# A change to a kernel

A Trainium2 kernel in raw Bass. Each change is traced through the code before it is run; then its result is given, and at the end why.

## The inputs

From the reference program:

~~~python
D_MODEL = 2048
BATCH = 1
SEQ = 512
DEPTH = 2
N_MIXERS = 2
ROPE_THETA = 500000.0
NORM_EPS = 1e-6
BLOCK = 128
POS_OFFSET_MAX = 1024
NEG_INF = -1e30
MLA_HEADS = 16
MLA_Q_RANK = 512
MLA_KV_RANK = 512
MLA_NOPE = 128
MLA_ROPE = 64
MLA_V = 128
MLA_WIDTH = MLA_HEADS * MLA_V
MLA_IN = MLA_Q_RANK + MLA_KV_RANK + MLA_ROPE + MLA_WIDTH
SWA_Q_HEADS = 32
SWA_KV_HEADS = 4
SWA_GROUP = SWA_Q_HEADS // SWA_KV_HEADS
SWA_HEAD_DIM = 64
SWA_WINDOW = 128
SWA_ROPE_DIM = SWA_HEAD_DIM // 4
SWA_WIDTH = SWA_Q_HEADS * SWA_HEAD_DIM
SWA_KV_WIDTH = SWA_KV_HEADS * SWA_HEAD_DIM
SWA_IN = SWA_WIDTH + 2 * SWA_KV_WIDTH + SWA_WIDTH
N_MLA = (DEPTH + 1) // 2
N_SWA = DEPTH // 2
DEPTH_2 = 1
CHUNK = 64
D_MIX = D_MODEL
SB_WIDTH = D_MIX // 2
LRU_WIDTH = D_MIX - SB_WIDTH
SB_HEAD_DIM = 128
SB_HEADS = SB_WIDTH // SB_HEAD_DIM
LRU_BLOCKS = 8
LRU_BLOCK_DIM = LRU_WIDTH // LRU_BLOCKS
CONV_WIDTH = 4
LRU_C = 8.0
Q_BLOCK = 128
EPS = 1e-6
D_IN = 4 * SB_WIDTH + 2 * LRU_WIDTH
def setup_inputs(seed=0):
    out = dict(first_inputs(seed))
    for name, value in second_inputs(seed + 1).items():
        if name != "x":
            out[name + "_2"] = value
    return out
def setup_inputs(seed=0):
    import zlib
    import numpy as np
    out = dict(_drawn_inputs(seed))
    spreads = {}
    factors = {'layer_norm': 3.785,
     'mla_q_norm': 8.0,
     'mla_kv_norm': 7.579,
     'swa_sinks': 6.419,
     'norm_gain_2': 5.326,
     'q_norm_gain_2': 8.0,
     'k_norm_gain_2': 8.0,
     'conv_b_2': 9.647,
     'lru_b_a_2': 64.0,
     'lru_b_x_2': 64.0}
    for name, (base, spread) in spreads.items():
        noise = np.random.default_rng([zlib.crc32(name.encode()), seed]).standard_normal(out[name].shape)
        drawn = base * np.exp(spread * noise) if base else spread * noise
        out[name] = __import__('jax').numpy.asarray(drawn.astype(out[name].dtype))
    for name, factor in factors.items():
        out[name] = (out[name] * factor).astype(out[name].dtype)
    return out
~~~

## The kernel

This version passes the check below. Parts that the changes do not touch are left out, as marked.

~~~python
from contextlib import ExitStack
import numpy as np
import concourse.bass as bass
from concourse import mybir
from concourse.alu_op_type import AluOpType as ALU
F32 = mybir.dt.float32
F32R = mybir.dt.float32r
I32 = mybir.dt.int32
ACT = mybir.ActivationFunctionType
AX = mybir.AxisListType
P = 128
S = 512
D = 2048
KC = D // P
NB = S // P
EPS = 1e-6
NEG = -1e30
THETA = 500000.0
H1, R1, NOPE, ROPE1, V1 = 16, 512, 128, 64, 128
RC = R1 // P
# ... lines 21 to 27 left out
H3, HD3, CONV = 8, 128, 4
SCALE3 = float(HD3) ** -0.5
LRU_C = 8.0
RAW, SPLIT, PIECES = 2, 8, 4
PIECE = 512
Q32 = 32
QUADS = P // Q32
SYNC_BANDS, SCALAR_BANDS = ((0, 1), (2, 3))
GATHER = 2 * 7 * P
SLOTS = 10 * Q32
SLOT_OF = [0, 4, 7, 9]
PAIR_SLOTS = 2 * 7 * Q32
TURN_PIECES = ((0, 0, 2), (0, 2, 2), (1, 1, 1), (1, 2, 2), (2, 2, 2), (3, 3, 1))
# ... lines 41 to 47 stand in the diff
    at = 0
    for name, n in sizes:
        table[name] = slice(at, at + n)
# ... lines 51 to 57 left out
NPARAM = columns(PARAM, [("g1", KC), ("g2", KC), ("gf", KC), ("g3", KC), ("gq", RC), ("gkv", RC), ("gq3", 1),
                         ("gk3", 1), ("conv_w", CONV * H3), ("conv_b", H3), ("b_a", H3), ("b_x", H3), ("lam", H3)])
LAYERS = 3
OUTPUTS = ("out1", "out2", "out3")
LAST = KC // 2 - 1
BEFORE = {1: ("mla", H1, 0), 2: ("swa", PAIRS, 1), 3: ("stick", H3, 5)}
# ... lines 64 to 69 stand in the diff
    "load": {
        "A": ("hi0 hi1 hi2 hi3 hi4 hi5 hi6 hi7 hi8 hi9 hi10 hi11 hi12 hi13 hi14 hi15 sq0 sq1 sq2 sq3 sq4 sq5 sq6 "
              "sq7 sq8 sq9 sq10 sq11 sq12 sq13 sq14 sq15").split(),
# ... lines 73 to 76 left out
    "in": {
        "T": "norm norms fold norm_tok".split(),
        "A": ("root hi0 sq0 hi1 sq1 hi2 sq2 table rope_sin hi3 sq3 hi4 sq4 rope_cos hi5 sq5 hi6 sq6 hi7 sq7 k_low "
# ... lines 80 to 155 left out
        for phase, (bodies, _, _) in PHASES.items():
# ... lines 157 to 160 left out
        engine, name = step.split(".")
# ... lines 162 to 165 left out
        self.eng, self.me, self.sems, self.steps = eng, me, sems, steps
        self.names, self.count, self.skipped, self.name = [], 0, 0, None
    def body(self, phase, i):
        self.skipped += len(self.names) - self.count
        self.name, self.i, self.count = phase, i, 0
        self.names = self.steps.table.get(phase, {}).get(self.me, [])
        assert isinstance(i, int) or not self.skipped or not self.names, (phase, self.me)
    def at(self, step, body=None, phase=None):
        return (self.sems[step[0]],
                self.steps.value(phase or self.name, step, self.i if body is None else body))
# ... lines 176 to 180 left out
        self.count, self.skipped = done, 0
        return self.sems[self.me], up
def lin(const, per, i):
    return const + i * per if per and not (isinstance(i, int) and i == 0) else const
def first_pieces(phases):
    at, found = 0, []
    for name, (_, units, tiles) in PHASES.items():
# ... lines 188 to 192 left out
class Tile:
    def __init__(self, phase, i, k=0, odd=None):
        at = 0
        for name, (_, units, tiles) in PHASES.items():
# ... lines 197 to 199 left out
        self.phase, self.i, self.k = phase, i, k
        self.per, self.at = PHASES[phase][2], at + k
        if PHASES[phase][1] == 1:
            self.per = 0
        self.slot = self.at % RAW
# ... lines 205 to 212 left out
        if self.phase in OUTPUTS and not (isinstance(self.i, int) and self.i == 0) or self.at < 2:
# ... lines 214 to 222 left out
        for first in reversed(FIRST_OUTPUT_PIECES):
# ... lines 224 to 227 left out
    def count(self, p):
        return lin(self.base() + self.order(p) + 1, PIECES * self.per, self.i)
    def used(self, p):
        return lin(self.base() + self.turn(p) + 1, PIECES * self.per, self.i)
# ... lines 232 to 235 left out
        if self.phase in OUTPUTS and isinstance(self.i, int) and self.i == 1:
            return self.base() + PIECES * (self.k + 1)
        if self.phase in OUTPUTS and not (isinstance(self.i, int) and self.i == 0):
            return lin(self.base() + 2 * PIECES - 1 + self.k - SPLIT, PIECES * self.per, self.i)
        if self.phase in ("kv", "stick") and self.k == 0 and (self.per == 0 or isinstance(self.i, int) and self.i == 0):
# ... lines 241 to 246 left out
def constants():
# ... lines 248 to 251 left out
    half = ROPE1 // 2
# ... lines 253 to 272 left out
    first = np.where(kk <= q, 0, NEG)
    band = np.where((kk > q) & (kk - P <= q), 0, NEG)
    c[:, CONST["band"]] = np.concatenate([first, band, band], 1)
# ... lines 276 to 280 left out
def build(nc, x, positions, sinks, params, consts, w, out):
    steps = Steps(STEPS)
    x_dram = nc.dram_tensor("x_feature_major", (KC, P, S), F32).ap()
    y_dram = nc.dram_tensor("y_feature_major", (KC, P, S), F32).ap()
    PT_STEP = 3 * P
# ... lines 286 to 291 stand in the diff
            y_whole = sb("y_whole", [P, KC, S], F32, scope)
        act_lo, act_hi = sb("act_lo", [P, KC, S], F32R), sb("act_hi", [P, KC, S], F32R)
        raw = sb("raw", [P, RAW, PIECES * PIECE])
        w_hi, w_lo = sb("w_hi", [P, SPLIT, PIECE], F32R), sb("w_lo", [P, SPLIT, PIECE], F32R)
# ... lines 296 to 298 left out
        with ExitStack() as scope:
            q_stack_b = sb("q_stack_b", [P, S], F32R, scope)
        acc = sb("acc", [P, S])
        square = sb("square", [P, 2, S])
        root = sb("root", [P, S])
        with ExitStack() as scope:
            xT = sb("xT", [P, KC, S], F32, scope)
            sb("between", [P, NB, D], F32, scope)
            out_tok = sb("out_tok", [P, 2, NB, P], F32, scope)
# ... lines 308 to 313 stand in the diff
            y_out = sb("y_out", [P, 2, S], F32, scope)
            rstd_kv = sb("rstd_kv", [P, S], F32, scope)
            kr_hi, kr_lo = sb("kr_hi", [P, S], F32R, scope), sb("kr_lo", [P, S], F32R, scope)
# ... lines 317 to 320 left out
            with ExitStack() as early:
                angle, early_b = sb("angle", [P, S], F32, early), sb("early_b", [P, S], F32, early)
# ... lines 323 to 325 left out
            gate, th = square[:, 0, :], root
            scaled_table, acc_q, acc_kv = prob[:, 0:S], acc, prob[:, S:2 * S]
# ... lines 328 to 354 left out
        with ExitStack() as scope:
# ... lines 356 to 364 left out
            with ExitStack() as late:
                y_lru = sb("y_lru", [P, H3 - 1, S], F32, late)
# ... lines 367 to 371 left out
            d_y = sb("d_y", [P, 2, S], F32, scope)
# ... lines 373 to 377 left out
        pp = [ctx.enter_context(nc.psum_tensor(f"pp{i}", [P, S], F32)) for i in range(2)]
        ps = [ctx.enter_context(nc.psum_tensor(f"ps{i}", [P, S], F32)) for i in range(3)]
        pt = [ctx.enter_context(nc.psum_tensor(f"pt{i}", [P, S], F32)) for i in range(2)]
        po = ctx.enter_context(nc.psum_tensor("po", [P, S], F32))
        def sem(name):
            return ctx.enter_context(nc.semaphore(name))
        sems = {e: sem(f"{n}_steps") for e, n in zip(ENGINES, ("tensor", "scalar", "vector", "gpsimd", "scalar_side", "vector_side"))}
        s_raw = [sem(f"raw{i}") for i in range(RAW)]
        s_ukv = sem("raw_ukv")
        s_hi, s_lo, s_used = sem("pieces_hi"), sem("pieces_lo"), sem("pieces_used")
        s_lru, s_ylru, s_dcon, s_pos, s_scon, s_par, s_const, s_spill, s_ystore, s_xfirst, s_out = (
            sem(n) for n in ("lru_weights", "y_lru_stored", "d_const", "pos", "s_const", "params", "const", "x_spilled", "y_stored", "x_first", "out"))
        s_xload = [sem(f"x_loaded{n}") for n in range(2)]
        s_yhi, s_yhi_g, s_ylo_g, s_ylo_v = sem("y_hi"), sem("y_hi_gpsimd"), sem("y_lo_gpsimd"), sem("y_lo_vector")
        s_turned = [sem(f"gathered_half{half}") for half in range(2)]
        s_values = [sem(f"values_half{half}") for half in range(2)]
# ... lines 394 to 399 stand in the diff
        def sc(name):
            s = CONST[name]
            return s_con[:, s.start - NCON:s.stop - NCON]
        def g(name, n):
            return par[:, PARAM[name].start + n:PARAM[name].start + n + 1]
        last_y = y_whole[:, KC - 1, :]
# ... lines 406 to 409 left out
        def up_parts(tile):
            r = raw[:, tile.slot, :]
# ... lines 412 to 416 left out
        def weight_dmas(tile):
            i, k = tile.i, tile.k
            dst = raw[:, tile.slot, :]
            if tile.phase == "mla" and k == 1:
# ... lines 421 to 423 left out
                first, second = up_parts(tile)
# ... lines 425 to 443 left out
        def load_piece(eng, tile, p):
            piece = slice(p * PIECE, (p + 1) * PIECE)
            eng.dma_start(raw[:, tile.slot, piece], w["mla_w_in_first"][tile.k, :, piece]).then_inc(s_first[tile.k][p], 16)
# ... lines 447 to 451 left out
        def raw_piece(tile, p):
            r = raw[:, tile.slot, :]
            if tile.phase == "mla" and tile.k == 1:
                first, second = up_parts(tile)
# ... lines 456 to 460 left out
            if tile.phase == "out3":
# ... lines 462 to 467 left out
        def hi(q, tile, p):
# ... lines 469 to 476 left out
            dst = split(w_hi, tile, p)
            if stacked(tile, p):
                dst = dst[:, :, 0:ROPE1]
            q.eng.activation(dst, raw_piece(tile, p), ACT.Copy).then_inc(s_hi, tile.ups(p))
        def lo(q, tile, p):
            q.eng.wait_ge(s_hi, tile.count(p))
            dst, high = split(w_lo, tile, p), split(w_hi, tile, p).bitcast(F32)
            if stacked(tile, p):
                dst, high = split(w_hi, tile, p)[:, :, ROPE1:P], high[:, :, 0:ROPE1]
# ... lines 486 to 488 left out
        def multiply_stacked(q, tile, p, psum, a_hi, a_lo, chunk, start, stop):
            q.eng.wait_ge(s_lo, tile.count(p))
            s = tile.piece_slot(p)
            for n in range(PIECE // P):
                both = w_hi[:, s, n * P:(n + 1) * P]
                q.eng.matmul(psum[:, :], both, a_hi[:, chunk + n, :], start=start and n == 0, stop=False, skip_group_check=True)
                last = q.eng.matmul(psum[0:ROPE1, :], both[:, 0:ROPE1], a_lo[:, chunk + n, :], start=False,
                                    stop=stop and n == PIECE // P - 1, skip_group_check=True)
            last.then_inc(s_used, 1)
        def multiply(q, tile, p, psum, a_hi, a_lo, chunk, start, stop, before=lambda chunk: None,
# ... lines 499 to 501 left out
            for n in chunks:
# ... lines 503 to 507 left out
                last = q.eng.matmul(psum[:, :], wl, ah, start=False, stop=stop and n == PIECE // P - 1)
            if chunks[-1] == PIECE // P - 1 and counted:
                last.then_inc(s_used, tile.ups(p) * counted)
        def multiply_tile(q, tile, psum, before=lambda chunk: None):
# ... lines 512 to 520 left out
        def products(q, psum, a, b, start, stop):
            q.eng.matmul(psum, a[0], b[0], start=start, stop=False)
            q.eng.matmul(psum, a[0], b[1], start=False, stop=False)
            return q.eng.matmul(psum, a[1], b[0], start=False, stop=stop)
        def loop(eng, a, b, step=1):
# ... lines 526 to 536 left out
            q = Program(eng, "S", sems, steps)
# ... lines 538 to 578 left out
        def store_y(q, phase, body, tile_at, step="V.y"):
            q.eng.wait_ge(*q.at(step, body=body, phase=phase))
            q.eng.dma_start(y_dram[tile_at], (y_out if phase == "mla" else s_y)[:, 0, :]).then_inc(s_ystore, 16)
        def load_y(q, n, part):
            attention, units, last = BEFORE[n]
# ... lines 584 to 588 left out
        def attention_dmas(q, phase, n):
            units, tiles = PHASES[phase][1:]
# ... lines 591 to 596 left out
            def unit(i, store, odd=None, turned=True):
                for k in range(tiles):
                    load_tile(q.eng, Tile(phase, i, k, odd))
                    if k == 0 and turned:
                        gather(i - 1)
                if store and phase == "mla":
                    store_y(q, phase, i - 1, i - 2)
                elif store:
                    store_y(q, phase, i - 1, i - 3, "V.y_prev")
# ... lines 606 to 629 left out
        def stick_dmas(q):
            units = PHASES["stick"][1]
            def lru_weights(i):
                if not (isinstance(i, int) and i == 0):
                    q.eng.wait_ge(*q.at("V.w_lo", body=i - 1, phase="stick"))
                for n, name in enumerate(("lru_w_a_2", "lru_w_x_2")):
                    q.eng.dma_start(d_w[:, n, :], w[name][bass.ds(i, 1)].rearrange("o i j -> (o i) j")).then_inc(s_lru, 16)
            def store(i, attention, lru):
                if attention:
                    q.eng.wait_ge(*q.at("V.y", body=i, phase="stick"))
                    q.eng.dma_start(y_dram[i - 1 + H3], d_y[:, 0, :]).then_inc(s_ystore, 16)
                if lru:
                    q.eng.wait_ge(*q.at("V.y_lru", body=i, phase="stick"))
                    q.eng.dma_start(y_dram[i], d_y[:, 1, :]).then_inc(s_ylru, 16)
            def unit(i, attention, lru):
                first = isinstance(i, int) and i == 0
                if not first:
                    for k in range(2):
                        load_tile(q.eng, Tile("stick", i, k))
                lru_weights(i)
                if not first:
                    store(i - 1, attention, lru)
                for k in range(2, 6):
                    if k == 3 and not first:
                        q.eng.wait_ge(*q.at("V.v_turned", body=i - 1, phase="stick"))
                        gather_dmas(q, P, range(QUADS), s_values)
                    if k == 5 and not first:
                        q.eng.wait_ge(*q.at("V.turned", body=i, phase="stick"))
                        gather_dmas(q, SLOTS, SYNC_BANDS)
                    load_tile(q.eng, Tile("stick", i, k))
# ... lines 660 to 663 left out
            load_tile(q.eng, Tile("out3", 0, 0))
            q.eng.wait_ge(*q.at("V.y_lru", body=units - 1, phase="stick"))
            q.eng.wait_ge(s_ylru, 16 * (H3 - 1))
            q.eng.dma_start(y_lru[:, 0:H3 - 1, :], y_dram[0:H3 - 1].rearrange("c p s -> p c s")).then_inc(s_yload[0], 16)
            store(units - 1, True, False)
            load_tile(q.eng, Tile("out3", 0, 1))
            load_y(q, 3, 2)
        def output_dmas(q, n, after):
# ... lines 672 to 676 left out
            if n > 1:
                q.eng.wait_ge(s_spill, 16 * 4 * (n - 1))
            def old_x(a, b):
                return x_chunks(a, b) if n == 1 else x_dram[a:b].rearrange("c p s -> p c s")
# ... lines 681 to 693 stand in the diff
                unit(i)
# ... lines 695 to 709 stand in the diff
            load_x(q.eng, 1)
            def x_hi(chunks):
                for j in chunks:
                    x_arrived(q, j)
                    copy_hi(q, act_hi[:, j, :], xT[:, j, :], f"hi{j}", g("g1", j))
            q.eng.wait_ge(*q.at("G.zero"))
            q.eng.activation(square[:, 1, 0:1], acc[:, 0:1], ACT.Copy)
            q.eng.wait_ge(s_par, 16)
            x_hi((0,))
            for part in range(4):
                hi(q, Tile("in", 0, 0), part)
                x_hi(range(4 * part if part else 1, 4 * part + 4))
                hi(q, Tile("in", 0, 1), part)
# ... lines 723 to 726 left out
        def squared(q, j):
            q.eng.wait_ge(*q.at(f"V.lo{j}"))
            q.eng.activation(xT[:, j, :], xT[:, j, :], ACT.Square).then_inc(*q.did(f"sq{j}"))
        def load_V(q):
            q.body("load", 0)
            def x_lo(chunks):
                for j in chunks:
                    q.eng.wait_ge(*q.at(f"A.hi{j}"))
                    q.eng.scalar_tensor_tensor(act_lo[:, j, :], xT[:, j, :], g("g1", j), act_hi[:, j, :].bitcast(F32),
                                               ALU.mult, ALU.subtract).then_inc(*q.did(f"lo{j}"))
# ... lines 737 to 1152 left out
        def mla_V(q, i, proj, attn, nxt, odd):
# ... lines 1154 to 1193 left out
            def turned_lo(b):
# ... lines 1195 to 1255 left out
        def pipelined(q, body, phase, after, lookahead=True):
            units = PHASES[phase][1]
# ... lines 1258 to 1271 left out
        def in_pairs(q, body, *after):
            def unit(i, odd, nxt, attn=True):
                body(q, i, True, attn, *((nxt,) if after else ()), odd)
# ... lines 1275 to 1286 left out
        def y_hi(q, n, chunks):
            for j in chunks:
                if j == KC - 1:
                    attention, units, _ = BEFORE[n]
                    q.eng.wait_ge(*q.at("V.y", phase=attention, body=units))
                elif n == LAYERS and j < H3:
                    if j == 0:
                        q.eng.wait_ge(s_yload[0], 16 * n)
                    if j % 4 == 0:
                        q.eng.wait_ge(s_used, Tile("stick", H3 - 1, GS).used(j // 4))
                elif j % 4 == 0 or n == LAYERS and j == Y_WHOLE_GPSIMD.stop:
                    q.eng.wait_ge(s_yload[j // 4], 16 * (n if j // 4 != 1 else min(n, 2)))
                if n == LAYERS and j in Y_WHOLE_GPSIMD:
                    q.eng.tensor_copy(act_hi[:, j, :], y_chunk(n, j)).then_inc(s_yhi_g, 1)
                else:
                    q.eng.activation(act_hi[:, j, :], y_chunk(n, j), ACT.Copy).then_inc(s_yhi, 1)
        def y_lo(q, n, chunks):
            for j in chunks:
                if n == LAYERS and j in Y_WHOLE_GPSIMD:
                    q.eng.wait_ge(s_yhi_g, Y_WHOLE_GPSIMD.index(j) + 1)
                else:
                    earlier = len(Y_WHOLE_GPSIMD) if n == LAYERS and j >= Y_WHOLE_GPSIMD.stop else 0
# ... lines 1309 to 1314 stand in the diff
                q.eng.wait_ge(s_ylo_g, before + Y_GPSIMD[n].index(j) + 1)
            else:
                by_vector = [m for m in range(KC) if m not in Y_GPSIMD[n]]
                q.eng.wait_ge(s_ylo_v, KC * (n - 1) - before + by_vector.index(j) + 1)
        def early_output(q, n, a, b, chunks=range(PIECE // P), counted=1):
            for m in range(a, b):
                p, k = divmod(m, 2)
                multiply(q, Tile(f"out{n}", 0, k), p, pp[k], act_hi, act_lo, 4 * p, p == 0, p == PIECES - 1,
                         (lambda j: y_split(q, n, j)) if k == 0 else lambda j: None, chunks, counted if m == b - 1 else 1)
        def output_bank(i, k):
            return ps[2 * k] if isinstance(i, int) and i == 1 else pp[k]
        def by_turns(q, phase, i, before, a=0):
            for m in range(a, 2 * PIECES):
                p, k = divmod(m, 2)
# ... lines 1329 to 1334 stand in the diff
                q.body(phase, i)
                by_turns(q, phase, i, lambda k: q.eng.wait_ge(*q.at(f"V.x{k}", i - 1)), a)
            q.body(phase, 0)
            if n == LAYERS:
                multiply(q, Tile(phase, 1, 0), 0, output_bank(1, 0), act_hi, act_lo, 0, True, False, counted=0)
                early_output(q, n, EARLY, 2 * PIECES, range(3, PIECE // P), 2)
                unit(1, 1)
# ... lines 1342 to 1351 stand in the diff
                q.body(phase, i)
                for m in range(1 if n == LAYERS and isinstance(i, int) and i == 0 else 0, 2 * PIECES):
                    p, k = divmod(m, 2)
                    hi(q, Tile(phase, i + 1, k), p)
# ... lines 1356 to 1361 stand in the diff
                side.body("angles2", 0)
                for name, table, arg in (("cos", s_cos, s_y[:, 0, :]), ("sin", s_sin, s_y[:, 1, :])):
                    q.eng.wait_ge(*side.at("W.r1"))
                    q.eng.activation(table[:, :], arg, ACT.Sin).then_inc(*side.did(name))
            with loop(q.eng, 2 if n == 1 else 1, LAST) as i:
                unit(i)
        def squares_A(q, n, i, k):
            last = not isinstance(i, int) or i < LAST
            src = xT[:, bass.ds(i * 2 + k, 1), :].rearrange("p o s -> p (o s)")
            q.eng.wait_ge(*q.at(f"V.x{k}"))
            if not (isinstance(i, int) and i == 0):
                step = f"G.sum{'_f' * (n == 2)}{k}"
                q.eng.wait_ge(*(q.at(step, i - 1) if last else q.at(step, LAST - 1, f"out{n}")))
            q.eng.activation(square[:, k, :], src, ACT.Square).then_inc(*q.did(f"sq{k}"))
            if n == 2:
# ... lines 1377 to 1386 stand in the diff
                        x_V(q, n, i, k)
                    if not last and not (n == LAYERS and first and m == 0):
                        lo(q, Tile(phase, i + 1, k), p)
            side = Program(q.eng, "W", sems, steps)
            def angles2_V():
# ... lines 1392 to 1396 left out
                angles_V(side, s_pos_f[:, :], c("freq", 1), s_y[:, 0, :], s_y[:, 1, :], root[:, :])
            unit(0)
# ... lines 1399 to 1410 stand in the diff
            old = xT[:, bass.ds(i * 2 + k, 1), :].rearrange("p o s -> p (o s)")
            if n == 3:
                q.eng.scalar_tensor_tensor(old, old, par[:, bass.ds(PARAM["gf"].start + i * 2 + k, 1)],
# ... lines 1414 to 1422 stand in the diff
                return
            q.body(f"out{n}", 0)
            squares_G(q, n, 0)
            with loop(q.eng, 1, LAST) as i:
                q.body(f"out{n}", i)
                squares_G(q, n, i)
        def squares_G(q, n, i):
            last = not isinstance(i, int) or i < LAST
            for k in range(2):
                for f, into, src in (("", acc[:, :], square), ("_f", acc_b, square_f))[:n]:
                    q.eng.wait_ge(*q.at(f"A.sq{f}{k}"))
                    if isinstance(i, int) and i == 0 and k == 0:
                        q.eng.tensor_copy(into, src[:, k, :]).then_inc(*q.did(f"sum{f}0"))
                    else:
                        if k:
                            q.eng.wait_ge(*q.at(f"G.sum{f}0"))
                        else:
                            q.eng.wait_ge(*(q.at(f"G.sum{f}1", i - 1) if last else q.at(f"G.sum{f}1", LAST - 1, f"out{n}")))
                        q.eng.tensor_tensor(into, into, src[:, k, :], ALU.add).then_inc(*q.did(f"sum{f}{k}"))
        def gain(n, j):
            return g("g2", j) if n == 1 else gains[:, j:j + 1]
        def last_unit_T(q, n):
            by_turns(q, f"out{n}", LAST, lambda k: q.eng.wait_ge(*q.at(f"V.x{k}", LAST - 1, f"out{n}")))
        def last_unit_A(q, n, after):
            def chunks(part):
                q.eng.wait_ge(s_used, Tile(f"out{n}", LAST, 1).used(part))
                for j in range(4 * part, 4 * part + 4):
                    if j == 14:
                        q.eng.wait_ge(*q.at("V.x0"))
                    if j == 15:
                        q.eng.wait_ge(*q.at("V.x1"))
# ... lines 1454 to 1493 left out
        def kv_T(q):
# ... lines 1495 to 1506 left out
            for n, (t_, v) in enumerate(DUP):
# ... lines 1508 to 1510 left out
                for m, psum in enumerate(pt):
                    d = s_dup[:, (2 * m + v) * P:(2 * m + v + 1) * P]
                    q.eng.matmul(psum[:, :], d, s_q_a[:, :] if t_ == 0 else s_pT_hi[:, 0:S], start=True, stop=False)
                    last = q.eng.matmul(psum[:, :], d, s_q_b[:, :] if t_ == 0 else s_pT_lo[:, 0:S], start=False, stop=True)
# ... lines 1515 to 1555 left out
        def kv_V(q):
# ... lines 1557 to 1577 left out
            for n in range(4):
                dst = s_gate if n % 2 else s_spin
# ... lines 1580 to 1598 left out
            for t_ in range(2):
                q.eng.wait_ge(*q.at(f"A.v_hi{t_}"))
                cols = slice(t_ * P, (t_ + 1) * P)
# ... lines 1602 to 1606 left out
        SUM_BANK = [po, ps[2]]
        PAIR_BANK = [pt[0], pt[1]]
        def turn_pair(q, h):
            rows = turned[:, :].rearrange("p (g n) -> p g n", g=QUADS)
# ... lines 1611 to 1995 left out
            multiply_tile(q, Tile("stick", 0, GL), pp[1])
# ... lines 1997 to 2014 left out
            q.eng.tensor_tensor(gains[:, :], par[:, PARAM["gf"]], par[:, PARAM["g3"]], ALU.mult).then_inc(*q.did("gains"))
# ... lines 2016 to 2444 left out
                q.eng.scalar_tensor_tensor(d_y[:, 1, :], d_gl[:, :], 0.5, d_silu_l[:, :], ALU.mult, ALU.mult).then_inc(*q.did("y_lru"))
# ... lines 2446 to 2479 left out
        block = ctx.enter_context(nc.Block())
# ... lines 2481 to 2515 left out
            q = Program(eng, "V", sems, steps)
# ... lines 2517 to 2531 left out
        def _(eng):
# ... lines 2533 to 2548 left out
            y_lo(q, 3, range(0, 8))
            for j in Y_WHOLE_GPSIMD:
# ... lines 2551 to 2556 stand in the diff
    import concourse.bacc as bacc
    from concourse.bass_utils import run_bass_kernel_spmd as run
# ... lines 2559 to 2579 left out
~~~

## The check

Each version is built for the chip and then run in the instruction-level simulator with its race detector on. The run must end, and the outputs must be finite and agree with the reference within bounds. A version can fail by a data race, a semaphore race, a deadlock, NaN or inf, wrong values, a read of memory that it has not written, or a refusal by the build. The simulator fills memory that was never written with NaN and refuses most reads of bytes that still belong to an earlier tile.

## Change 1, to the kernel above

~~~diff
--- before.py
+++ after.py
@@ -41,7 +41,7 @@
 PHASES = {"load": (1, 0, 0), "in": (1, 1, 9), "mla": (H1 + 1, H1, 2), "out1": (KC // 2 - 1, KC // 2, 2),
           "angles2": (1, 0, 0), "norm2": (1, 0, 0), "kv": (1, 1, 4), "swa": (PAIRS + 1, PAIRS, 2),
           "out2": (KC // 2 - 1, KC // 2, 2), "norm3": (1, 0, 0), "stick": (H3 + 1, H3, 6),
-          "out3": (KC // 2, KC // 2, 2)}
+          "out3": (2, KC // 2, 2)}
 CONST = {}
 PARAM = {}
 def columns(table, sizes):
@@ -64,6 +64,10 @@
 EARLY = 6
 Y_GPSIMD = {1: range(0, 8), 2: range(4, 8), 3: range(0, 12)}
 Y_WHOLE_GPSIMD = range(8, 10)
+PLAIN_LAST = 2
+HALF_K, HALF_S = KC // 2, S // 2
+PRODUCTS = ("11", "12", "s1", "s2", "s3", "s4", "22")
+RING = (2, 3, 0, 1)
 X_GROUPS = [(0, 1), (1, 2), (2, 4), (4, 8), (8, 12), (12, 16)]
 STICK_TILES = [4, 5, 0, 1, 2, 3]
 STEPS = {
@@ -286,6 +290,8 @@
     with ExitStack() as ctx:
         def sb(name, shape, dt=F32, scope=ctx):
             return scope.enter_context(nc.sbuf_tensor(name, shape, dt))
+        with ExitStack() as scope:
+            low = sb("low", [P, 2 * GATHER + 256], F32, scope)
         turned, gathered = sb("turned", [P, GATHER]), sb("gathered", [P, GATHER])
         sb("below", [P, 256])
         with ExitStack() as scope:
@@ -308,6 +314,12 @@
             square_f = sb("square_f", [P, 6, S], F32, scope)
             rstd_f, gains = sb("rstd_f", [P, S], F32, scope), sb("gains", [P, KC], F32, scope)
         acc_b = out_tok[:, 0, :, :].rearrange("p b n -> p (b n)")
+        with ExitStack() as scope:
+            sb("over_x", [P, KC, S], F32, scope)
+            t1, t2, t3 = (sb(n, [P, 2, HALF_K, HALF_S], F32R, scope) for n in ("t1", "t2", "t3"))
+        chain = low[:, 0:HALF_K * HALF_S].rearrange("p (c n) -> p c n", c=HALF_K)
+        w_sum = low[:, 8 * HALF_S:12 * HALF_S]
+        p1_sum, q_sum, u_sum = (low[:, (12 + n) * HALF_S:(13 + n) * HALF_S] for n in range(3))
         with ExitStack() as scope:
             c_hi, c_lo = sb("c_hi", [P, 2 * RC, S], F32R, scope), sb("c_lo", [P, 2 * RC, S], F32R, scope)
             rope_table = sb("rope_table", [P, S], F32, scope)
@@ -394,6 +406,11 @@
         s_first = [[sem(f"first{k}_{p}") for p in range(PIECES)] for k in range(2)]
         s_x = [sem(f"x{n}") for n in range(len(X_GROUPS))]
         s_yload = [sem(f"y_loaded{n}") for n in range(4)]
+        s_block = {b: sem(f"block{b}") for b in ("11", "12", "21", "22")}
+        s_wsum, s_whi, s_wlo, s_product = sem("weight_sums"), sem("weights_hi"), sem("weights_lo"), sem("products_done")
+        s_tsum, s_thi, s_tlo, s_ycopy = sem("y_sums"), sem("y_sums_hi"), sem("y_sums_lo"), sem("y_again")
+        s_part, s_old, s_oldsum, s_new = sem("parts_copied"), sem("old_scaled"), sem("old_summed"), sem("new_x")
+        s_out2, s_sums = sem("out_second"), sem("parts_summed")
         def c(name, n=None):
             s = CONST[name]
             return con[:, s] if n is None else con[:, s.start + n:s.start + n + 1]
@@ -681,13 +698,14 @@
             q.eng.dma_start(xT[:, 0:2, :], old_x(0, 2)).then_inc(s_xfirst, 16)
             q.eng.dma_start(xT[:, 2:KC // 2, :], old_x(2, KC // 2)).then_inc(s_xload[0], 16)
             units = PHASES[phase][1]
+            if n == LAYERS:
+                strassen_dmas(q, old_x)
+                return
             def unit(i):
                 for k in range(2):
                     load_tile(q.eng, Tile(phase, i, k))
                 if isinstance(i, int) and i == 2:
                     q.eng.dma_start(xT[:, KC // 2:KC, :], old_x(KC // 2, KC)).then_inc(s_xload[1], 16)
-                if n == LAYERS:
-                    store_out(q, i - 2)
             unit(2)
             unit(3)
             with loop(q.eng, 4, units) as i:
@@ -695,15 +713,45 @@
             if n < LAYERS:
                 for k in range(2):
                     load_tile(q.eng, Tile(after, 0, k))
-            if n == LAYERS:
-                store_out(q, units - 2)
-                store_out(q, units - 1)
-                q.eng.wait_ge(s_out, 16 * 2 * units)
-                q.eng.wait_ge(s_spill, 16 * 4 * (n - 1))
-        def store_out(q, i):
-            for k in range(2):
+        def store_out(q, i, k):
+            if i < PLAIN_LAST:
                 q.eng.wait_ge(*q.at(f"V.x{k}", i, "out3"))
-                q.eng.dma_start(out[bass.ds((i * 2 + k) * P, P), :], x_new(i)[:, k, :]).then_inc(s_out, 16)
+            else:
+                q.eng.wait_ge(s_new, 4 * (i - PLAIN_LAST) + 3 + k)
+            q.eng.dma_start(out[(i * 2 + k) * P:(i * 2 + k + 1) * P, :], x_new(i, k)).then_inc((s_out, s_out2)[k], 16)
+        def strassen_dmas(q, old_x):
+            units = KC // 2
+            def block(i, b):
+                k, rows = int(b[0]) - 1, (1 - (int(b[1]) - 1)) * HALF_K
+                src = w["w_out_2"].rearrange("(c p) n -> p c n", p=P)[:, rows:rows + HALF_K, (2 * i + k) * P:(2 * i + k + 1) * P]
+                q.eng.dma_start(raw_block(b).rearrange("p (c n) -> p c n", n=P), src).then_inc(s_block[b], 16)
+            q.eng.dma_start(xT[:, HALF_K:KC - 1, :], y_dram[HALF_K:KC - 1].rearrange("c p s -> p c s")).then_inc(s_ycopy, 16)
+            q.eng.wait_ge(s_lo, Tile("out3", PLAIN_LAST - 1, 1).count(PIECES - 1))
+            for b in ("11", "12", "22", "21"):
+                block(PLAIN_LAST, b)
+            store_out(q, 0, 0)
+            store_out(q, 0, 1)
+            q.eng.wait_ge(s_tlo, 4)
+            q.eng.dma_start(xT[:, HALF_K:KC, :], old_x(HALF_K, KC)).then_inc(s_xload[1], 16)
+            store_out(q, 1, 0)
+            store_out(q, 1, 1)
+            for i in range(PLAIN_LAST, units):
+                n = i - PLAIN_LAST
+                if i + 1 < units:
+                    q.eng.wait_ge(s_wsum, 4 * n + 3)
+                    q.eng.wait_ge(s_wlo, split_of(i, "11"))
+                    block(i + 1, "11")
+                    q.eng.wait_ge(s_wlo, split_of(i, "s3"))
+                    block(i + 1, "21")
+                    q.eng.wait_ge(s_wlo, split_of(i, "s4"))
+                    block(i + 1, "12")
+                    q.eng.wait_ge(s_wlo, split_of(i, "22"))
+                    block(i + 1, "22")
+                store_out(q, i, 0)
+                store_out(q, i, 1)
+            q.eng.wait_ge(s_out, 16 * units)
+            q.eng.wait_ge(s_out2, 16 * units)
+            q.eng.wait_ge(s_spill, 16 * 4 * (LAYERS - 1))
         def load_A(q):
             q.body("load", 0)
             load_x(q.eng, 0)
@@ -1309,6 +1357,9 @@
                     q.eng.wait_ge(s_yhi, KC * (n - 1) + j - earlier + 1)
                 q.eng.tensor_tensor(act_lo[:, j, :], y_chunk(n, j), act_hi[:, j, :].bitcast(F32),
                                     ALU.subtract).then_inc(s_ylo_g if j in Y_GPSIMD[n] else s_ylo_v, 1)
+        def y_lo_count(j):
+            by_vector = [m for m in range(KC) if m not in Y_GPSIMD[LAYERS]]
+            return KC * (LAYERS - 1) - sum(len(Y_GPSIMD[m]) for m in range(1, LAYERS)) + by_vector.index(j) + 1
         def y_split(q, n, j):
             before = sum(len(Y_GPSIMD[m]) for m in range(1, n))
             if j in Y_GPSIMD[n]:
@@ -1329,6 +1380,201 @@
                 if p == 0 and not (isinstance(i, int) and i == 1):
                     before(k)
                 multiply(q, Tile(phase, i, k), p, output_bank(i, k), act_hi, act_lo, 4 * p, p == 0, p == PIECES - 1)
+        def raw_block(b):
+            at = (int(b[1]) - 1) * HALF_K * P
+            return raw[:, int(b[0]) - 1, at:at + HALF_K * P]
+        def split_of(i, product):
+            return len(PRODUCTS) * (i - PLAIN_LAST) + PRODUCTS.index(product) + 1
+        def weights_of(product):
+            return {"s1": w_sum, "s2": w_sum, "s3": raw_block("21"), "s4": raw_block("12")}.get(product) \
+                if product[0] == "s" else raw_block(product)
+        def ring_of(i, product, buf):
+            slot = RING[(split_of(i, product) - 1) % len(RING)]
+            return buf[:, 2 * slot:2 * slot + 2, :].rearrange("p s n -> p (s n)")
+        def y_of(product, c):
+            early, late = slice(0, HALF_S), slice(HALF_S, S)
+            if product in ("s1", "s2", "s3"):
+                t = {"s1": t1, "s2": t2, "s3": t3}[product]
+                return t[:, 0, c, :], t[:, 1, c, :]
+            chunk, cols = {"11": (c, early), "12": (HALF_K + c, early), "s4": (HALF_K + c, late), "22": (c, late)}[product]
+            return act_hi[:, chunk, cols], act_lo[:, chunk, cols]
+        BANK_OF = {"11": (0, 0), "s2": (0, 1), "12": (1, 0), "s3": (1, 1), "s1": (2, 0), "s4": (2, 1), "22": (3, 0)}
+        def product_bank(product):
+            bank, half = BANK_OF[product]
+            return (pp[0], pp[1], pt[0], pt[1])[bank][:, half * HALF_S:(half + 1) * HALF_S]
+        def strassen_T(q):
+            for i in range(PLAIN_LAST, KC // 2):
+                n, first = i - PLAIN_LAST, i == PLAIN_LAST
+                for product in PRODUCTS:
+                    q.eng.wait_ge(s_wlo, split_of(i, product))
+                    if product == "11":
+                        if first:
+                            q.eng.wait_ge(*q.at("V.x0", 0))
+                            q.eng.wait_ge(*q.at("V.x1", 0))
+                        else:
+                            q.eng.wait_ge(s_part, n)
+                    if product in ("12", "s3", "s4", "22") and not first:
+                        q.eng.wait_ge(s_new, 4 * (n - 1) + 1 + ("12", "s3", "s4", "22").index(product))
+                    if product in ("s2", "s1") and not first:
+                        q.eng.wait_ge(s_sums, 2 * (n - 1) + 1 + ("s2", "s1").index(product))
+                    if first and product in ("s1", "s2", "s3", "22"):
+                        q.eng.wait_ge(s_tlo, 1 + ("s1", "s2", "s3", "22").index(product))
+                    high, low_ = ring_of(i, product, w_hi), ring_of(i, product, w_lo)
+                    for c in range(HALF_K):
+                        cols = slice(c * P, (c + 1) * P)
+                        m = products(q, product_bank(product), (high[:, cols], low_[:, cols]), y_of(product, c),
+                                     c == 0, c == HALF_K - 1)
+                    m.then_inc(s_product, 1)
+        def y_sum_places():
+            again = xT[:, HALF_K:KC, :]
+            return again[:, :, 0:HALF_S], again[:, :, HALF_S:S]
+        def y_sums_A(q):
+            places = y_sum_places()
+            late = slice(HALF_S, S)
+            q.eng.wait_ge(*q.at("V.y", phase="stick", body=H3))
+            for n, (dst, src) in enumerate(((t1[:, 0], chain), (t2[:, 0], chain), (t3[:, 0], places[1]),
+                                            (act_hi[:, 0:HALF_K, late], places[0]))):
+                q.eng.wait_ge(s_tsum, (1, 3, 3, 4)[n])
+                if n == 3:
+                    q.eng.wait_ge(s_used, Tile("out3", PLAIN_LAST - 1, 1).used(1))
+                q.eng.activation(dst, src, ACT.Copy).then_inc(s_thi, 1)
+        def y_sums_V(q):
+            places = y_sum_places()
+            late = slice(HALF_S, S)
+            for n, (dst, src, high) in enumerate(((t1[:, 1], chain, t1[:, 0]), (t2[:, 1], chain, t2[:, 0]),
+                                                  (t3[:, 1], places[1], t3[:, 0]),
+                                                  (act_lo[:, 0:HALF_K, late], places[0], act_hi[:, 0:HALF_K, late]))):
+                q.eng.wait_ge(s_thi, n + 1)
+                q.eng.tensor_tensor(dst, src, high.bitcast(F32), ALU.subtract).then_inc(s_tlo, 1)
+        def y_sums_G(q):
+            early, late = slice(0, HALF_S), slice(HALF_S, S)
+            before, after = y_sum_places()
+            last = HALF_K - 1
+            q.eng.wait_ge(*q.at("V.turned_lo", phase="stick", body=H3 - 1))
+            q.eng.wait_ge(*q.at("V.y_lru", phase="stick", body=H3 - 1))
+            q.eng.wait_ge(s_yload[0], 16 * LAYERS)
+            q.eng.tensor_tensor(chain[:, 0:last, :], y_lru[:, :, late], y_lru[:, :, early], ALU.subtract)
+            q.eng.tensor_tensor(chain[:, last, :], d_y[:, 1, late], d_y[:, 1, early], ALU.subtract).then_inc(s_tsum, 1)
+            q.eng.wait_ge(s_ylo_v, y_lo_count(KC - 1))
+            again = xT[:, KC - 1, :]
+            q.eng.tensor_tensor(again, act_hi[:, KC - 1, :].bitcast(F32), act_lo[:, KC - 1, :].bitcast(F32), ALU.add).then_inc(s_ycopy, 1)
+            q.eng.wait_ge(s_ycopy, 17)
+            q.eng.wait_ge(s_tlo, 1)
+            q.eng.tensor_tensor(chain, after, chain, ALU.subtract).then_inc(s_tsum, 1)
+            q.eng.wait_ge(s_tsum, 2)
+            q.eng.tensor_tensor(after[:, 0:last, :], after[:, 0:last, :], y_lru[:, :, late], ALU.subtract)
+            q.eng.tensor_tensor(after[:, last, :], after[:, last, :], d_y[:, 1, late], ALU.subtract).then_inc(s_tsum, 1)
+            q.eng.tensor_tensor(before, before, chain, ALU.subtract).then_inc(s_tsum, 1)
+        def split_hi(q, i, product):
+            g = split_of(i, product) - 1
+            if g < len(RING):
+                q.eng.wait_ge(s_used, Tile("out3", PLAIN_LAST - 1, 1).used(g))
+            else:
+                q.eng.wait_ge(s_product, g - len(RING) + 1)
+            n = i - PLAIN_LAST
+            if product[0] == "s":
+                q.eng.wait_ge(s_wsum, 4 * n + {"s1": 1, "s3": 2, "s2": 3, "s4": 4}[product])
+            else:
+                q.eng.wait_ge(s_block[product], 16 * (n + 1))
+            q.eng.activation(ring_of(i, product, w_hi), weights_of(product), ACT.Copy).then_inc(s_whi, 1)
+        def split_lo(q, i, product):
+            q.eng.wait_ge(s_whi, split_of(i, product))
+            q.eng.tensor_tensor(ring_of(i, product, w_lo), weights_of(product), ring_of(i, product, w_hi).bitcast(F32),
+                                ALU.subtract).then_inc(s_wlo, 1)
+        def strassen_A(q):
+            for product in PRODUCTS[0:4]:
+                split_hi(q, PLAIN_LAST, product)
+            for i in range(PLAIN_LAST, KC // 2):
+                n = i - PLAIN_LAST
+                q.eng.wait_ge(s_product, split_of(i, "11"))
+                if n:
+                    q.eng.wait_ge(s_oldsum, 4 * (n - 1) + 1)
+                    q.eng.wait_ge(s_sums, 2 * (n - 1) + 1)
+                q.eng.activation(p1_sum, product_bank("11"), ACT.Copy).then_inc(s_part, 1)
+                for product in PRODUCTS[4:]:
+                    split_hi(q, i, product)
+                if i + 1 < KC // 2:
+                    for product in PRODUCTS[0:4]:
+                        split_hi(q, i + 1, product)
+        def strassen_V(q):
+            def scale_old(i):
+                if i == HALF_K // 2:
+                    q.eng.wait_ge(s_xload[1], 16 * LAYERS)
+                for k in range(2):
+                    old = xT[:, 2 * i + k, :]
+                    m = q.eng.scalar_tensor_tensor(old, old, g("gf", 2 * i + k), rstd_f[:, :], ALU.mult, ALU.mult)
+                m.then_inc(s_old, 1)
+            def new(i, product, k, cols, sums):
+                n = i - PLAIN_LAST
+                q.eng.wait_ge(s_product, split_of(i, product))
+                q.eng.wait_ge(s_oldsum, 4 * n + sums)
+                q.eng.wait_ge((s_out, s_out2)[k], 16 * i)
+                q.eng.tensor_tensor(x_new(i, k)[:, cols], product_bank(product), xT[:, 2 * i + k, cols], ALU.add).then_inc(s_new, 1)
+            early, late = slice(0, HALF_S), slice(HALF_S, S)
+            for i in range(PLAIN_LAST, KC // 2):
+                n, more = i - PLAIN_LAST, i + 1 < KC // 2
+                split_lo(q, i, "s3")
+                new(i, "12", 0, early, 1)
+                split_lo(q, i, "s4")
+                split_lo(q, i, "22")
+                q.eng.wait_ge(s_product, split_of(i, "s2"))
+                q.eng.wait_ge(s_part, n + 1)
+                if n:
+                    q.eng.wait_ge(s_oldsum, 4 * n)
+                q.eng.tensor_tensor(q_sum, product_bank("s2"), p1_sum, ALU.add).then_inc(s_sums, 1)
+                q.eng.wait_ge(s_sums, 2 * n + 1)
+                q.eng.tensor_tensor(u_sum, product_bank("s1"), q_sum, ALU.add).then_inc(s_sums, 1)
+                if more:
+                    scale_old(i + 1)
+                    split_lo(q, i + 1, "11")
+                new(i, "s3", 1, late, 2)
+                if more:
+                    split_lo(q, i + 1, "12")
+                new(i, "s4", 0, late, 3)
+                if more:
+                    split_lo(q, i + 1, "s1")
+                new(i, "22", 1, early, 4)
+                if more:
+                    split_lo(q, i + 1, "s2")
+        def strassen_G(q):
+            def sums(i, *wanted):
+                n = i - PLAIN_LAST
+                for s in wanted:
+                    if s == "s1":
+                        q.eng.wait_ge(s_block["21"], 16 * (n + 1))
+                        q.eng.wait_ge(s_block["22"], 16 * (n + 1))
+                        if n:
+                            q.eng.wait_ge(s_wlo, split_of(i - 1, "s2"))
+                        m = q.eng.tensor_tensor(w_sum, raw_block("21"), raw_block("22"), ALU.add)
+                    if s == "s3":
+                        q.eng.wait_ge(s_block["11"], 16 * (n + 1))
+                        q.eng.wait_ge(s_wsum, 4 * n + 1)
+                        m = q.eng.tensor_tensor(raw_block("21"), raw_block("11"), raw_block("21"), ALU.subtract)
+                    if s == "s2":
+                        q.eng.wait_ge(s_wlo, split_of(i, "s1"))
+                        m = q.eng.tensor_tensor(w_sum, w_sum, raw_block("11"), ALU.subtract)
+                    if s == "s4":
+                        q.eng.wait_ge(s_wlo, split_of(i, "12"))
+                        q.eng.wait_ge(s_wsum, 4 * n + 3)
+                        m = q.eng.tensor_tensor(raw_block("12"), raw_block("12"), w_sum, ALU.subtract)
+                    m.then_inc(s_wsum, 1)
+            def add(i, k, cols, part):
+                old = xT[:, 2 * i + k, cols]
+                q.eng.tensor_tensor(old, old, part, ALU.add).then_inc(s_oldsum, 1)
+            early, late = slice(0, HALF_S), slice(HALF_S, S)
+            sums(PLAIN_LAST, "s1", "s3", "s2")
+            for i in range(PLAIN_LAST, KC // 2):
+                n = i - PLAIN_LAST
+                sums(i, "s4")
+                q.eng.wait_ge(s_part, n + 1)
+                q.eng.wait_ge(s_old, n + 1)
+                add(i, 0, early, p1_sum)
+                q.eng.wait_ge(s_sums, 2 * n + 2)
+                add(i, 1, late, u_sum)
+                add(i, 0, late, u_sum)
+                add(i, 1, early, q_sum)
+                if i + 1 < KC // 2:
+                    sums(i + 1, "s1", "s3", "s2")
         def output_T(q, n):
             phase = f"out{n}"
             def unit(i, a=0):
@@ -1342,10 +1588,13 @@
             else:
                 early_output(q, n, EARLY, 2 * PIECES)
                 unit(1)
+            if n == LAYERS:
+                strassen_T(q)
+                return
             with loop(q.eng, 2, PHASES[phase][0]) as i:
                 unit(i)
-        def x_new(i):
-            return d_y if isinstance(i, int) and i == 1 else square
+        def x_new(i, k):
+            return (acc, root)[k][:, :] if i == 1 else square[:, k, :]
         def output_A(q, n):
             phase, units = f"out{n}", PHASES[f"out{n}"][1]
             def unit(i):
@@ -1356,6 +1605,10 @@
                     if n < LAYERS and p == PIECES - 1:
                         squares_A(q, n, i, k)
             unit(0)
+            if n == LAYERS:
+                y_sums_A(q)
+                strassen_A(q)
+                return
             if n == 1:
                 unit(1)
                 side = Program(q.eng, "B", sems, steps)
@@ -1377,10 +1630,10 @@
                 q.eng.activation(square_f[:, k, :], src, ACT.Square,
                                  scale=par[:, bass.ds(PARAM["gf"].start + i * 2 + k, 1)]).then_inc(*q.did(f"sq_f{k}"))
         def output_V(q, n):
-            phase, units = f"out{n}", PHASES[f"out{n}"][1]
+            phase = f"out{n}"
             def unit(i):
                 q.body(phase, i)
-                first, last = (isinstance(i, int) and i == m for m in (0, units - 1))
+                first, last = isinstance(i, int) and i == 0, n == LAYERS and i == 1
                 for m in range(2 * PIECES):
                     p, k = divmod(m, 2)
                     if p == PIECES - 1:
@@ -1399,12 +1652,22 @@
             if n == 1:
                 angles2_V()
             q.eng.wait_ge(s_xload[0], 16 * n)
+            if n == LAYERS:
+                y_sums_V(q)
+                m = [q.eng.scalar_tensor_tensor(xT[:, j, :], xT[:, j, :], g("gf", j), rstd_f[:, :], ALU.mult, ALU.mult)
+                     for j in (2 * PLAIN_LAST, 2 * PLAIN_LAST + 1)][-1]
+                m.then_inc(s_old, 1)
+                for product in PRODUCTS[0:2]:
+                    split_lo(q, PLAIN_LAST, product)
+                unit(1)
+                for product in PRODUCTS[2:4]:
+                    split_lo(q, PLAIN_LAST, product)
+                strassen_V(q)
+                return
             unit(1)
             q.eng.wait_ge(s_xload[1], 16 * n)
             with loop(q.eng, 2, LAST) as i:
                 unit(i)
-            if n == LAYERS:
-                unit(LAST)
         def x_V(q, n, i, k):
             if isinstance(i, int) and i == 0 and k == 0:
                 q.eng.wait_ge(s_xfirst, 16 * n)
@@ -1414,9 +1677,7 @@
                                                   rstd_f[:, :], ALU.mult, ALU.mult).then_inc(*q.did(f"old{k}"))
                 q.eng.wait_ge(*q.at(f"V.old{k}"))
             multiplied(q, Tile(f"out{n}", i, k))
-            if n == LAYERS and not (isinstance(i, int) and i < 2):
-                q.eng.wait_ge(s_out, lin(0, 32, i))
-            dst = x_new(i)[:, k, :] if n == LAYERS else old
+            dst = x_new(i, k) if n == LAYERS else old
             q.eng.tensor_tensor(dst, output_bank(i, k)[:, :], old, ALU.add).then_inc(*q.did(f"x{k}"))
         def output_G(q, n):
             if n == LAYERS:
@@ -2551,6 +2812,8 @@
                 y_hi(q, 3, range(j, j + 1))
                 y_lo(q, 3, range(j, j + 1))
             y_lo(q, 3, range(10, 12))
+            y_sums_G(q)
+            strassen_G(q)
 WEIGHTS = ["mla_w_in", "mla_w_uq", "mla_w_ukv", "mla_w_out", "swa_w_in", "swa_w_out", "w_in_2", "w_out_2", "lru_w_a_2",
            "lru_w_x_2"]
 def kernel(**inputs):
~~~

### Trace

1. Hunks, in order.
- `PHASES["out3"]` first count becomes 2; units stay 8.
- New constants: `PLAIN_LAST`=2, `HALF_K`=8, `HALF_S`=256, seven `PRODUCTS`, `RING`=(2,3,0,1).
- SBUF: `low` [P,3840] laid over `turned`, `gathered` and `below`; `t1..t3` laid after the bytes of `xT`; views `chain`, `w_sum`, `p1_sum`, `q_sum`, `u_sum`.
- Eighteen new semaphores.
- DMA: `strassen_dmas` and a per-half `store_out`.
- Tensor: `strassen_T`, on `pp[0..1]` and `pt[0..1]`, in half banks.
- Scalar, Vector and GpSimd: `y_sums_*`, `split_hi`, `split_lo`, `strassen_*`.
- `x_new(i,k)`: `acc`/`root` for unit 1, `square` otherwise. The old `s_out` wait in `x_V` goes.

2. Space of the overlay. `low` is 2·1792+256 = 3840 floats. `chain` takes 0..2047, `w_sum` 2048..3071, and the three sums 3072..3839. Exactly 3840, so all fit. `t1..t3` are 3·2·8·256·4 = 49152 bytes. The printed neighbours after `xT` are `between` (32768), `out_tok` (4096) and `square_f` (12288), also 49152, so `rstd_f`, still read later, appears to start right after them. Most of the stick buffers over the same bytes are in lines left out; nothing is concluded there.

3. Which weight goes with which y? `rows = (1 - (int(b[1]) - 1)) * HALF_K`: block x1 takes weight chunks 8..15, block x2 takes 0..7. `stick_dmas` stores LRU at `y_dram[i]` and attention at `y_dram[i - 1 + H3]`, so swapped halves are plausible; the plain path's offset is not printed. Call the weight blocks A11, A12, A21, A22 (first digit: output tile k) and the y blocks B11 (chunks 0..7, early), B12 (0..7, late), B21 (8..15, early), B22 (8..15, late).

4. Deadlock question on s2. For unit 2, GpSimd runs `sums(.., "s1", "s3", "s2")`; s2 waits `s_wlo` ≥ 3. Vector emits `split_lo` for 11 and 12, then `unit(1)`, then s1 and s2. Scalar does the first four `split_hi` after `y_sums_A`; s1 needs `s_wsum` 1 and s2 needs 3. The chain advances. The ring slots at first use wait on `used(g)` of unit 1, which Tensor reaches from earlier tiles.

5. Middle unit, i=3 (n=1). Tensor's 11 waits `s_wlo` 8 and `s_part` 1. Scalar's split of unit 3's 11 has g=7 and waits `s_product` 4. The DMA queue refills 11 after `s_wsum` 3 and `s_wlo` 1, 21 after `s_wlo` 5, 12 after 6, 22 after 7. Each count follows the last reader: A11 is read by the s3 and s2 sums (`s_wsum` 3) and its own split. GpSimd's next s1 waits both blocks at 32 and `s_wlo` 4. No cycle.

6. Last unit, i=7 (n=5). Vector skips the look-ahead, DMA skips the refills, and the final store waits are `s_new` 23 and 24 of 24 increments. `s_out` and `s_out2` each collect eight stores, 128 = 16·8. `new` waits 16·i before it rewrites `square`, so all earlier stores of that half have landed. This ends cleanly.

7. Sums of y on GpSimd. `chain` = B12−B11 (T1). After `s_tlo` 1, `chain` = B22−T1 (T2). After `s_tsum` 2, `after` = B22−B12 (T3). Then `before` = B21−T2. `s_tlo` 1 implies both split readers of T1 have finished; T2's readers wait for `s_tsum` 3, and `chain` is not rewritten afterward. `xT` 8..15 is reloaded only after `s_tlo` 4. The y reload's dependence on the stores sits in `load_y`, which is left out.

8. Sums of weights. s1 = A21+A22; s3 = A11−A21; s2 = s1−A11; s4 = A12−s2. In place, `raw_block("21")` becomes s3 after `s_wsum` 4n+1, and `w_sum` becomes s2 after s1 is split. s4 waits until 12 is split and s2 is done. These are sound.

9. PSUM sharing. `BANK_OF` puts 11 and s2 in `pp[0]`, 12 and s3 in `pp[1]`, s1 and s4 in `pt[0]`. The Trainium skill says two engines on one bank and quadrant at once collide even at disjoint columns. Can Scalar's read of 11 meet Tensor's s2? No wait orders them: s2 waits `s_wlo` and `s_tlo` (first), not `s_part` of its own unit. In time, Tensor first runs 12 and s1, 48 matmuls in other banks, while the Scalar copy starts as soon as 11 ends. The same gap covers Vector's read of 12 before s3. The bytes are disjoint and earlier groups in the bank are complete, so cleared bits harm nothing. An unordered bank pair is real in principle, but an overlap is unlikely.

10. Now the algebra of the outputs. `q_sum` = P(s2)+P(11). `u_sum` = P(s1)+`q_sum`.
- k=0 early: `add(i, 0, early, p1_sum)` plus `new(i, "12", 0, early, 1)` gives A11·B11+A12·B21. Right.
- k=0 late: `u_sum` plus P(s4), with s4·B22. s1T1+s2T2+A11B11 = A11·B12+s2·B22, and adding (A12−s2)·B22 gives A11B12+A12B22. Right.
- k=1 late: `u_sum` plus P(s3). A11B12+s2·B22+(A11−A21)(B22−B12) = A21·B12+A22·B22. Right.

11. k=1 early: `add(i, 1, early, q_sum)` and `new(i, "22", 1, early, 4)`. The y operand of 22 is `act_hi[:, c, late]`, overwritten with B21−T2. The sum is A11B11+(A21+A22−A11)T2+A22B21−A22T2 = A11B11+A22B21+(A21−A11)T2. The target is A21B11+A22B21. The difference is (A21−A11)(T2−B11), and T2−B11 = B22−B12 = T3. So the result is short by s3·T3, exactly product s3.

12. Could s3 reach that quarter elsewhere? Product 22 has its own half bank, `pt[1]` columns 0..255, and starts with `c == 0`. Product s3 goes to `pp[1]` late and is consumed only by `new(i, "s3", 1, late, 2)`. `strassen_G` has four adds, of p1, u, u and q; none carries s3. No other write reaches `x_new(i,1)` early. The term is absent in all six units.

13. Size of the error: a product of weight differences with y differences over 1024 terms, comparable to or larger than the projection itself, at tokens 0..255 of rows (2i+1)·128 for i=2..7. It is finite.

14. Weighing. The semaphore counts advance and the run is expected to end. The missing s3·T3 is certain on every schedule and finite, so the comparison should reject it. The untimed sharing of PSUM banks is the second risk; it would come first only if the checker treats a whole bank as one location without regard to time. Forecast: wrong values.

Verdict before the run: it gives wrong values (chance of passing: 4 in 100).

### Result

The version failed with a data race.

~~~text
PsumBankConflict: PSUM bank conflict (core 0): PE WRITE(pp0) and the earlier Activation READ(pp0) both use PSUM bank 0, partitions 0-31, and nothing orders them: the earlier instruction is Activation instruction #1833 and engine PE is only synchronized with Activation instructions through #1832.
Prior Instruction I-8986 : ACT Activation wait:S[products_done]>=1 out=[dt.float32@low_set+3072:[[3840, 128], [1, 256]]] in=[dt.float32@pp0_set:[[512, 128], [1, 256]], 0, 1, 0] func=ActivationFunctionType.Copy  update:S[parts_copied]++1
Current Instruction I-5931 :  PE Matmult wait:S[y_sums_lo]>=2 out=[dt.float32@pp0_set+256:[[512, 128], [1, 256]]] in=[dt.float32r@t2_set:[[4096, 128], [1, 256]], dt.float32r@w_hi_set+1024:[[4096, 128], [1, 128]]] start_tensor_calc=True stop_tensor_calc=False tile_size=(128, 128) tile_position=(0, 0) 
~~~

## Trying a fix

Step 9 names this pair: PE's s2 matmul, waiting only for `y_sums_lo` 2, is unordered after Activation #1833 reading `pp0`. s3 after 12 and s4 after s1 share the slip. Each needs its own unit's reader. Steps 11 and 12's missing s3 term also needs adding.

~~~diff
--- before.py
+++ after.py
@@ -412,4 +412,5 @@
         s_part, s_old, s_oldsum, s_new = sem("parts_copied"), sem("old_scaled"), sem("old_summed"), sem("new_x")
         s_out2, s_sums = sem("out_second"), sem("parts_summed")
+        s_p7 = sem("s3_added")
         def c(name, n=None):
             s = CONST[name]
@@ -1418,4 +1419,10 @@
                     if product in ("s2", "s1") and not first:
                         q.eng.wait_ge(s_sums, 2 * (n - 1) + 1 + ("s2", "s1").index(product))
+                    if product == "s2":
+                        q.eng.wait_ge(s_part, n + 1)
+                    if product == "s3":
+                        q.eng.wait_ge(s_new, 4 * n + 1)
+                    if product == "s4":
+                        q.eng.wait_ge(s_sums, 2 * n + 2)
                     if first and product in ("s1", "s2", "s3", "22"):
                         q.eng.wait_ge(s_tlo, 1 + ("s1", "s2", "s3", "22").index(product))
@@ -1529,4 +1536,7 @@
                     split_lo(q, i + 1, "11")
                 new(i, "s3", 1, late, 2)
+                q.eng.wait_ge(s_oldsum, 4 * n + 4)
+                old = xT[:, 2 * i + 1, early]
+                q.eng.tensor_tensor(old, product_bank("s3"), old, ALU.add).then_inc(s_p7, 1)
                 if more:
                     split_lo(q, i + 1, "12")
@@ -1534,4 +1544,5 @@
                 if more:
                     split_lo(q, i + 1, "s1")
+                q.eng.wait_ge(s_p7, n + 1)
                 new(i, "22", 1, early, 4)
                 if more:
~~~

Tensor now starts the second half of each shared bank after the first half's reader; the next unit's first halves are covered by Vector's program order before `s_wlo`. Neither 12's nor s1's reader needs the held product, so no cycle appears. Vector adds s3 to the early quarter after GpSimd's fourth add, and 22 waits for it. One semaphore is added and no space. Left-out uses of the banks and rounding remain the risks. Chance of passing: 77 in 100.

The patched version passed the check.

The run confirms that the three waits order the shared banks for the check, and that values agree once s3 reaches the early quarter; no hunk ran alone, and the patched version was not run on a chip. It cures both faults and gives up overlap between one half's reader and the other half's matmuls. The cause's "waiting only for `y_sums_lo` 2" is false: Tensor first waits for `s_wlo` 4.

## Why change 1 failed

The Trainium skill's PSUM page keeps engines apart by bank and 32-partition quadrant, so disjoint column halves do not exempt a pair. Before the change, each output tile accumulated in a whole bank, and `by_turns` waited on `V.x{k}` before reusing `pp[k]`.

On a chip, the skill says an overlap in time raises `PSUM_COLLISION` and may corrupt the read. The unpatched code neither forces nor forbids that overlap. "s2" also waits for a Vector `split_lo` issued after the Scalar split, so an actual collision is unclear (not run).

The second fault rests on algebra: k=1 early also needs s3·T3, the same product that k=1 late uses.

The trace in hindsight. Step 9 found the pair and wrote "No wait orders them". It then set the pair aside as "an overlap is unlikely", and step 14 ranked it second. It took elapsed time for ordering, although the check runs a race detector that asks for a wait.

Step 9 also says the copy "starts as soon as 11 ends". In the first unit it is queued behind four `split_hi` calls, the last of them for "s2".

"The same gap covers Vector's read of 12" is false too. `strassen_V` issues `split_lo(q, i, "s3")`, which can release Tensor into `pp[1]`, just before `new(i, "12", 0, early, 1)` reads it.

Steps 10 to 12 hold by the algebra: s3 is missing from k=1 early, a separate fault that the first run did not reach. The patched version adds `product_bank("s3")` into the old x of that quarter after `s_oldsum` 4n+4, and its values pass. The missing term was never run without the race, so step 13's size estimate is untested.

To carry over. When a change packs two products into halves of one PSUM bank, look for a wait chain, in one direction or the other, between any two accesses by different engines to that bank in the same quadrant, whichever half each one touches. Matmuls issued in between give time but no order.
